# A change to a kernel

A Trainium2 kernel in Tile. Each change is traced through the code before it is run; then its result is given, and at the end why.

## The inputs

From the reference program:

~~~python
D_MODEL = 2048
BATCH = 1
SEQ = 512
DEPTH = 1
MIX_WIDTH = D_MODEL
DIFF_WIDTH = MIX_WIDTH // 2
MLA_WIDTH = MIX_WIDTH - DIFF_WIDTH
DH_DIFF = 64
DV_DIFF = 2 * DH_DIFF
H_DIFF = DIFF_WIDTH // DV_DIFF
QK_NOPE = 128
QK_ROPE = 64
QK_HEAD = QK_NOPE + QK_ROPE
V_MLA = 128
H_MLA = MLA_WIDTH // V_MLA
Q_LORA = 512
KV_LORA = 256
ROPE_THETA = 10000.0
D_FF = ((8 * D_MODEL + 3 * 256 - 1) // (3 * 256)) * 256
REL_BUCKETS = 32
REL_MAX_DIST = 128
Q_BLOCK = 128
EPS = 1e-6
Q_DIFF_COLS = H_DIFF * 2 * DH_DIFF
K_DIFF_COLS = H_DIFF * 2 * DH_DIFF
V_DIFF_COLS = H_DIFF * DV_DIFF
IN_COLS = Q_DIFF_COLS + K_DIFF_COLS + V_DIFF_COLS + Q_LORA + KV_LORA + QK_ROPE
kernel_name = "hybrid_diffattn_mla_adaln_encoder"
_drawn_inputs = setup_inputs
def setup_inputs(seed: int = 0) -> dict:
    key = jax.random.key(seed)
    ks = jax.random.split(key, 24)
    f32 = jnp.float32
    L = DEPTH
    def w(k, shape, fan_in, scale=1.0):
        return jax.random.normal(k, shape, f32) * (scale * fan_in ** -0.5)
    def gain(k, shape):
        return 1.0 + 0.02 * jax.random.normal(k, shape, f32)
    return {
        "x": jax.random.normal(ks[0], (BATCH, SEQ, D_MODEL), f32),
        "c": jax.random.normal(ks[1], (BATCH, D_MODEL), f32),
        "rel_bias": 0.5 * jax.random.normal(ks[2], (REL_BUCKETS, H_DIFF), f32),
        "w_ada": w(ks[3], (L, D_MODEL, 6 * D_MODEL), D_MODEL, 0.5),
        "b_ada": 0.1 * jax.random.normal(ks[4], (L, 6 * D_MODEL), f32),
        "g_norm1": gain(ks[5], (L, D_MODEL)),
        "w_in": w(ks[6], (L, D_MODEL, IN_COLS), D_MODEL),
        "g_q_diff": gain(ks[7], (L, DH_DIFF)),
        "g_k_diff": gain(ks[8], (L, DH_DIFF)),
        "lambda_vecs": 0.1 * jax.random.normal(ks[9], (L, 4, DH_DIFF), f32),
        "g_subln": gain(ks[10], (L, DV_DIFF)),
        "g_q_a": gain(ks[11], (L, Q_LORA)),
        "w_q_b": w(ks[12], (L, Q_LORA, H_MLA * QK_HEAD), Q_LORA),
        "g_kv_a": gain(ks[13], (L, KV_LORA)),
        "w_kv_b": w(ks[14], (L, KV_LORA, H_MLA * (QK_NOPE + V_MLA)), KV_LORA),
        "g_q_mla": gain(ks[15], (L, QK_HEAD)),
        "g_k_mla": gain(ks[16], (L, QK_HEAD)),
        "w_out": w(ks[17], (L, MIX_WIDTH, D_MODEL), MIX_WIDTH),
        "g_norm2": gain(ks[18], (L, D_MODEL)),
        "w_gate": w(ks[19], (L, D_MODEL, D_FF), D_MODEL),
        "w_up": w(ks[20], (L, D_MODEL, D_FF), D_MODEL),
        "w_down": w(ks[21], (L, D_FF, D_MODEL), D_FF),
    }
def setup_inputs(seed=0):
    import zlib
    import numpy as np
    out = dict(_drawn_inputs(seed))
    spreads = {}
    factors = {'rel_bias': 3.503,
     'g_norm1': 8.0,
     'g_q_diff': 8.0,
     'g_k_diff': 8.0,
     'lambda_vecs': 8.0,
     'g_subln': 24.239,
     'g_q_a': 8.0,
     'w_q_b': 3.462,
     'g_kv_a': 8.0,
     'g_q_mla': 8.0,
     'g_k_mla': 8.0,
     'g_norm2': 8.0}
    for name, (base, spread) in spreads.items():
        noise = np.random.default_rng([zlib.crc32(name.encode()), seed]).standard_normal(out[name].shape)
        drawn = base * np.exp(spread * noise) if base else spread * noise
        out[name] = __import__('jax').numpy.asarray(drawn.astype(out[name].dtype))
    for name, factor in factors.items():
        out[name] = (out[name] * factor).astype(out[name].dtype)
    return out
~~~

## The kernel

This version passes the check below.

~~~python
import math
from contextlib import ExitStack
import numpy as np
import concourse.bass as bass
import concourse.tile as tile
from concourse import mybir
from concourse._compat import with_exitstack
F32 = mybir.dt.float32
F32R = mybir.dt.float32r
AF = mybir.ActivationFunctionType
ALU = mybir.AluOpType
AX = mybir.AxisListType
PSUM = bass.MemoryType.PSUM
DRAM = bass.MemoryType.DRAM
P = 128
D = 2048
S = 512
NT = S // P
KC = D // P
H = 8
DFF = 5632
QL = 512
KVL = 256
ROPE = 64
NOPE = 128
QKH = 192
EPS = 1e-6
LAMBDA_INIT = 0.8 - 0.6 * math.exp(-0.3 * 0)
ORDERED = {mybir.EngineType.PE}
N_SLOTS = 45
FIRST = 4
BLOCKS = ((0, 2), (2, 2), (4, 4), (8, 4), (12, 4))
PARTS = (4, 4, 4, 4, 3, 3)
class Weights:
    def __init__(self, nc, pool, plan):
        self.nc, self.pool, self.plan = nc, pool, plan
        self.raw, self.parts, self.at = {}, {}, 0
        self.flip = 0
    def load(self, i):
        if i >= len(self.plan) or i in self.raw or i in self.parts:
            return
        _, shape, srcs, _ = self.plan[i]
        n = int(np.prod(shape))
        raw = self.pool.tile([P, 1024], F32, tag="raw", bufs=3, name="raw")
        if len(srcs.shape) == 3:
            self.nc.sync.dma_start(out=raw[:, :n].rearrange("p (k n) -> p k n", k=shape[0]), in_=srcs)
        else:
            rv = raw[:, :n].rearrange("p (k s n) -> p k s n", k=shape[0], s=3)
            for k in range(shape[0]):
                self.nc.sync.dma_start(out=rv[:, k], in_=srcs[:, k])
        self.raw[i] = raw
    def split(self, i):
        if i >= len(self.plan) or i in self.parts:
            return
        self.load(i)
        nc = self.nc
        _, shape, _, eng = self.plan[i]
        n = int(np.prod(shape))
        raw = self.raw.pop(i)
        hi = self.pool.tile([P, 1024], F32R, tag="hi", bufs=2, name="hi")
        lo = self.pool.tile([P, 1024], F32R, tag="lo", bufs=2, name="lo")
        nc.scalar.copy(out=hi[:, :n], in_=raw[:, :n])
        if eng == "alt":
            self.flip ^= 1
            eng = "dve" if self.flip else "pool"
        e = nc.vector if eng == "dve" else nc.gpsimd
        e.tensor_tensor(out=lo[:, :n], in0=raw[:, :n], in1=hi[:, :n].bitcast(F32), op=ALU.subtract)
        self.parts[i] = tuple(w[:, :n].rearrange("p (k n) -> p k n", k=shape[0]) for w in (hi, lo))
    def get(self, key):
        i = self.at
        assert self.plan[i][0] == key, (self.plan[i][0], key)
        self.at += 1
        self.split(i)
        self.load(i + 1)
        self.split(i + 1)
        self.load(i + 2)
        return self.parts.pop(i)
class Filler:
    def __init__(self, gen):
        self.gen, self.debt, self.done = gen, 0.0, False
    def run(self, us):
        self.debt += us
        while self.debt > 0 and not self.done:
            t = next(self.gen, None)
            if t is None:
                self.done = True
            elif t == 0:
                self.debt = 0
            else:
                self.debt -= t
    def until(self, cond):
        while not cond() and not self.done:
            if next(self.gen, None) is None:
                self.done = True
    def finish(self):
        self.until(lambda: False)
def weight_plan(a):
    w_in = a["w_in"][0]
    qkv = w_in[:, 0:3 * H * P].rearrange("(k p) (s n) -> p k s n", p=P, s=3)
    plan = []
    def rows(w, r0, nk, c0, n):
        return w[r0:r0 + nk * P, c0:c0 + n].rearrange("(k p) n -> p k n", p=P)
    def add_in(h, j):
        plan.append((("in", h, j), [2, 384], qkv[:, 2 * j:2 * j + 2, :, h * P:(h + 1) * P], "pool"))
    for k0, nk in BLOCKS:
        for h in range(FIRST):
            for j in range(k0 // 2, (k0 + nk) // 2):
                add_in(h, j)
    for h in range(FIRST, H):
        for j in range(KC // 2):
            add_in(h, j)
    c0 = 3 * H * P
    for i in range(2):
        for j in range(KC // 4):
            plan.append((("cq", i, j), [4, 256], rows(w_in, j * 512, 4, c0 + i * 256, 256), "pool"))
    for j in range(KC // 2):
        plan.append((("ckv", j), [2, 320], rows(w_in, j * 256, 2, c0 + QL, 320), "pool"))
    def add_out(b, j0, j1):
        for j in range(j0, j1):
            plan.append((("out", b, j), [2, 512], rows(a["w_out"][0], j * 256, 2, b * 512, 512), "alt"))
    for pr in range(4):
        for j in range(2):
            plan.append((("qb", pr, j), [2, 384], rows(a["w_q_b"][0], j * 256, 2, pr * 384, 384), "pool"))
        plan.append((("kvb", pr), [2, 512], rows(a["w_kv_b"][0], 0, 2, pr * 512, 512), "pool"))
        if pr == 1:
            add_out(2, 0, 4)
        elif pr == 3:
            add_out(3, 0, 4)
    add_out(0, 0, 8)
    add_out(1, 0, 8)
    add_out(2, 4, 8)
    add_out(3, 4, 8)
    def pair(j):
        for k4 in range(4):
            for n in ("gate", "up"):
                plan.append(((n, j, k4), [4, 256], rows(a["w_" + n][0], k4 * 512, 4, j * 256, 256), "alt"))
    j = 0
    pair(0)
    for i, n in enumerate(PARTS):
        for q in range(1, n):
            pair(j + q)
        if i + 1 < len(PARTS):
            pair(j + n)
        for b in range(4):
            for q in range(n):
                plan.append((("down", b, j + q), [2, 512], rows(a["w_down"][0], (j + q) * 256, 2, b * 512, 512),
                             "alt"))
        j += n
    return plan
@with_exitstack
def hybrid_layer(ctx, tc, a, out):
    nc = tc.nc
    act, dve, pool, pe, sp = nc.scalar, nc.vector, nc.gpsimd, nc.tensor, nc.sync
    w_ada = a["w_ada"][0].rearrange("(p q) n -> p q n", q=KC)
    b_ada = a["b_ada"]
    x = a["x"][0]
    const = ctx.enter_context(tc.tile_pool(name="const", bufs=1))
    big = ctx.enter_context(tc.tile_pool(name="big", bufs=1))
    wp = ctx.enter_context(tc.tile_pool(name="wp", bufs=1))
    psum = ctx.enter_context(tc.tile_pool(name="psum", bufs=4, space=PSUM))
    dram = ctx.enter_context(tc.tile_pool(name="dram", bufs=1, space=DRAM))
    W = Weights(nc, wp, weight_plan(a))
    def open_pool(name):
        p = tc.tile_pool(name=name, bufs=1, reuse_waits="tile")
        return p, p.__enter__()
    def close_pool(p):
        p[0].__exit__(None, None, None)
    def slot(name, dt=F32R):
        return big.tile([P, S], dt, tag="A", bufs=N_SLOTS, name=name)
    def bank(tag, name):
        return psum.tile([P, 512], F32, tag=tag, name=name)
    turn, spare = [0], ["tmp"]
    def next_tag():
        turn[0] ^= 1
        return "tmp" if turn[0] else "acc"
    def f(ap):
        return ap.bitcast(F32)
    def tsl(t):
        return slice(t * P, (t + 1) * P)
    def mm3(o, ah, al, bh, bl, start, stop):
        pe.matmul(o, ah, bh, start=start, stop=False)
        pe.matmul(o, al, bh, start=False, stop=False)
        pe.matmul(o, ah, bl, start=False, stop=stop)
    ident = const.tile([P, P], F32, name="ident")
    sp.dma_start(out=ident, in_=a["ident"])
    c_col = const.tile([P, KC], F32, name="c_col")
    sp.dma_start(out=c_col, in_=a["c"][0].rearrange("(p q) -> p q", q=KC))
    act.activation(c_col, c_col, AF.Silu)
    ones = const.tile([P, 1], F32, name="ones")
    dve.memset(ones, 1.0)
    ones_r = const.tile([P, P], F32R, name="ones_r")
    act.activation(ones_r, ident, AF.Identity, scale=0.0, bias=ones)
    mhalf = const.tile([P, 4 * NT], F32, name="mhalf")
    dve.memset(mhalf, -0.5)
    def rsqrt(dst, src, scale, eps=EPS):
        n = src.shape[-1]
        pool.tensor_scalar(out=dst, in0=src, scalar1=scale, scalar2=eps, op0=ALU.mult, op1=ALU.add)
        pool.tensor_tensor(out=dst, in0=dst, in1=mhalf[:, :n], op=ALU.pow)
    sh = open_pool("sh")
    st = open_pool("st")
    stage = st[1].tile([P, P], F32, name="stage")
    (C_G1, C_BSH1, C_BSC1, C_G2, C_BSH2, C_BSC2, C_SUB, C_GQ, C_GK, C_QM, C_KM, C_QA, C_KVA, N_SMALL) = (
        0, 16, 32, 48, 64, 80, 96, 97, 98, 99, 100, 101, 105, 107)
    small = const.tile([P, N_SMALL], F32, name="small")
    def rows(r, src, n):
        sp.dma_start(out=stage[r:r + n, :], in_=src.rearrange("(r n) -> r n", n=P))
    N_FIRST = 48
    rows(C_G1, a["g_norm1"][0], 16)
    rows(C_BSH1, b_ada[0, 0:2 * D], 32)
    def scol(c, n=1):
        return small[:, c:c + n]
    anti = const.tile([P, P], F32, name="anti")
    G1 = const.tile([P, KC], F32, name="G1")
    SH1 = const.tile([P, KC], F32, name="SH1")
    G2 = const.tile([P, KC], F32, name="G2")
    SH2 = const.tile([P, KC], F32, name="SH2")
    nlam = const.tile([P, 1], F32, name="nlam")
    vecd = dram.tile([H, 1024], F32, name="vecd")
    rowd = dram.tile([1, D], F32, name="rowd")
    def ada_sum(raws, accs, col0, width, nq, bias=None):
        acc = accs()
        if bias is not None:
            pool.memset(acc[:, :width], 0.0)
            sp.dma_start(out=acc[0:1, :width], in_=bias)
        for j in range(KC // nq):
            raw = raws()
            raw = raw[:, :nq * width].rearrange("p (q n) -> p q n", q=nq)
            sp.dma_start(out=raw, in_=w_ada[:, nq * j:nq * (j + 1), col0:col0 + width])
            for i in range(nq):
                q = nq * j + i
                if bias is None and q == 0:
                    dve.tensor_scalar(out=acc[:, :width], in0=raw[:, i, :width], scalar1=c_col[:, 0:1], scalar2=None,
                                      op0=ALU.mult)
                else:
                    dve.scalar_tensor_tensor(out=acc[:, :width], in0=raw[:, i, :width], scalar=c_col[:, q:q + 1],
                                             in1=acc[:, :width], op0=ALU.mult, op1=ALU.add)
            yield None
        yield acc
    def ada_scale_shift(raws, accs, p_scale, p_shift, k0, nk, G, SH, cg, cbs, cbh, wait, nq=None):
        ks = slice(k0, k0 + nk)
        sums = []
        for part in (p_scale, p_shift):
            acc = None
            for acc in ada_sum(raws, accs, part * D + k0 * P, nk * P, nq or 8 // nk):
                if acc is None:
                    yield None
            sums.append(acc)
        for _ in range(wait):
            yield None
        ps = bank(spare[0], "ps_ada")
        for i, acc in enumerate(sums):
            for m in range(nk):
                pe.matmul(ps[:, i * nk + m:i * nk + m + 1], acc[:, tsl(m)], ones, start=True, stop=True)
        dve.tensor_tensor(out=G[:, ks], in0=ps[:, 0:nk], in1=scol(cbs + k0, nk), op=ALU.add)
        dve.tensor_tensor(out=G[:, ks], in0=G[:, ks], in1=scol(cg + k0, nk), op=ALU.mult)
        dve.tensor_tensor(out=SH[:, ks], in0=ps[:, nk:2 * nk], in1=scol(cbh + k0, nk), op=ALU.add)
        yield None
    def ada_row(raws, accs, part, c0, width, nq, tag, emit):
        acc = None
        col0 = part * D + c0
        for acc in ada_sum(raws, accs, col0, width, nq, b_ada[0:1, col0:col0 + width]):
            if acc is None:
                yield None
        ah, al = accs(F32R), accs(F32R)
        act.copy(out=ah[:, :width], in_=acc[:, :width])
        dve.tensor_tensor(out=al[:, :width], in0=acc[:, :width], in1=f(ah)[:, :width], op=ALU.subtract)
        yield None
        ps = bank(tag or spare[0], "ps_row")
        pe.matmul(ps[:, :width], ones_r, ah[:, :width], start=True, stop=False)
        pe.matmul(ps[:, :width], ones_r, al[:, :width], start=False, stop=True)
        emit(ps[:, :width], c0, width)
        yield None
    def raws0():
        return st[1].tile([P, 1024], F32, tag="araw", bufs=5, name="araw")
    def accs0(dt=F32):
        return st[1].tile([P, 512], dt, tag="acc", bufs=4, name="adaacc")
    ssq1 = st[1].tile([P, NT, 4], F32, name="ssq1")
    rstd1 = st[1].tile([P, NT], F32, name="rstd1")
    xs = [[slot("xs", F32) for _ in range(4)] for _ in range(NT)]
    for t in range(NT):
        for b in range(4):
            sp.dma_start(out=xs[t][b], in_=x[t * P:(t + 1) * P, b * 512:(b + 1) * 512])
    ps = bank("tmp", "ps_small")
    pe.transpose(ps[:, :N_FIRST], stage[:N_FIRST, :], ident[:N_FIRST, :N_FIRST])
    dve.tensor_copy(out=small[:, :N_FIRST], in_=ps[:, :N_FIRST])
    dve.tensor_scalar(out=scol(C_BSC1, 16), in0=scol(C_BSC1, 16), scalar1=1.0, scalar2=None, op0=ALU.add)
    stage2 = st[1].tile([P, P], F32, name="stage2")
    def load_small():
        def rows(r, src, n):
            act.dma_start(out=stage2[r - N_FIRST:r - N_FIRST + n, :], in_=src.rearrange("(r n) -> r n", n=P))
        act.dma_start(out=anti, in_=a["anti"])
        rows(C_G2, a["g_norm2"][0], 16)
        rows(C_BSH2, b_ada[0, 3 * D:5 * D], 32)
        rows(C_SUB, a["g_subln"][0], 1)
        for r, g in ((C_GQ, "g_q_diff"), (C_GK, "g_k_diff")):
            act.dma_start(out=stage2[r - N_FIRST:r - N_FIRST + 1, :].rearrange("r (a b) -> r a b", a=2),
                         in_=a[g][0:1, :].unsqueeze(1).broadcast_to([1, 2, 64]))
        rows(C_QM, a["g_q_mla"][0, 0:NOPE], 1)
        rows(C_KM, a["g_k_mla"][0, 0:NOPE], 1)
        rows(C_QA, a["g_q_a"][0], 4)
        rows(C_KVA, a["g_kv_a"][0], 2)
    def use_small():
        n = N_SMALL - N_FIRST
        ps = bank(spare[0], "ps_small")
        pe.transpose(ps[:, :n], stage2[:n, :], ident[:n, :n])
        dve.tensor_copy(out=small[:, N_FIRST:], in_=ps[:, :n])
        for c, n, s1, op in ((C_BSC2, 16, 1.0, ALU.add), (C_SUB, 1, 1.0 - LAMBDA_INIT, ALU.mult),
                             (C_GQ, 1, 0.125, ALU.mult), (C_QM, 1, QKH ** -0.5, ALU.mult)):
            dve.tensor_scalar(out=scol(c, n), in0=scol(c, n), scalar1=s1, scalar2=None, op0=op)
    for t in range(NT):
        for b in range(4):
            sq = st[1].tile([P, 512], F32, tag="sq", bufs=2, name="sq1")
            act.activation(sq, xs[t][b], AF.Square, accum_out=ssq1[:, t, b:b + 1])
        dve.tensor_reduce(out=rstd1[:, t:t + 1], in_=ssq1[:, t, :], axis=AX.X, op=ALU.add)
        rsqrt(rstd1[:, t:t + 1], rstd1[:, t:t + 1], 1.0 / D)
        for b in range(4):
            dve.tensor_scalar(out=xs[t][b], in0=xs[t][b], scalar1=rstd1[:, t:t + 1], scalar2=None, op0=ALU.mult)
    xnT = []
    for kc in range(KC):
        ps = bank("tmp", "ps_x")
        for t in range(NT):
            pe.transpose(ps[:, tsl(t)], xs[t][kc // 4][:, tsl(kc % 4)], ident)
        xt = slot("xnT", F32)
        act.copy(out=xt, in_=ps)
        xnT.append(xt)
    hT = [None] * KC
    def modulation(k0, nk):
        yield from ada_scale_shift(raws0, accs0, 1, 0, k0, nk, G1, SH1, C_G1, C_BSC1, C_BSH1, 2)
        for kc in range(k0, k0 + nk):
            hh, hl = slot("hh"), slot("hl")
            xt = xnT[kc]
            dve.tensor_scalar(out=xt, in0=xt, scalar1=G1[:, kc:kc + 1], scalar2=SH1[:, kc:kc + 1],
                              op0=ALU.mult, op1=ALU.add)
            act.copy(out=hh, in_=xt)
            pool.tensor_tensor(out=hl, in0=xt, in1=f(hh), op=ALU.subtract)
            hT[kc] = (hh, hl)
            yield None
    def raw_tile(name="raw_in"):
        return sh[1].tile([P, 384], F32, tag="rin", bufs=16, name=name)
    def project(pss, lhs, width, chunks, k0=0, n=None, first=True, last=True, fine=False):
        n = len(lhs) if n is None else n
        kc = k0
        for key in chunks:
            wh, wl = W.get(key)
            nk = wh.shape[1]
            def mm(t, i):
                hh, hl = lhs[kc + i]
                mm3(pss[t][:, :width], hh[:, tsl(t)], hl[:, tsl(t)], wh[:, i], wl[:, i],
                    first and kc + i == k0, last and kc + i == k0 + n - 1)
            if kc + nk < k0 + n:
                for i in range(nk):
                    for t in range(NT):
                        mm(t, i)
                        if fine:
                            yield 3 * width * 0.000424
                    if not fine:
                        yield 12 * width * 0.000424
            else:
                for t in range(NT):
                    for i in range(nk):
                        mm(t, i)
                    if t % 2 or fine:
                        yield (1 if fine else 2) * 3 * nk * width * 0.000424
            kc += nk
    raw_in = {}
    def head_block(h, k0, nk, tag):
        pss = [bank(tag, "ps_in") for _ in range(NT)]
        yield from project(pss, hT, 384, [("in", h, j) for j in range(k0 // 2, (k0 + nk) // 2)], k0, nk)
        if k0 == 0:
            raw_in[h] = [raw_tile() for _ in range(NT)]
        for t in range(NT):
            if k0 == 0:
                act.copy(out=raw_in[h][t], in_=pss[t][:, :384])
            elif t % 2 and k0 + nk < KC:
                tm = st[1].tile([P, 512], F32, tag="sq", bufs=2, name="tm")[:, :384]
                act.copy(out=tm, in_=pss[t][:, :384])
                pool.tensor_tensor(out=raw_in[h][t], in0=raw_in[h][t], in1=tm, op=ALU.add)
            else:
                dve.tensor_tensor(out=raw_in[h][t], in0=raw_in[h][t], in1=pss[t][:, :384], op=ALU.add)
    def block(key, chunks, width):
        pss = [bank("acc", "ps_in") for _ in range(NT)]
        yield from project(pss, hT, width, chunks)
        while len(raw_in) >= FIRST:
            yield 0
        r = [raw_tile() for _ in range(NT)]
        for t in range(NT):
            act.copy(out=r[t][:, :width], in_=pss[t][:, :width])
        raw_in[key] = r
    for _ in modulation(*BLOCKS[0]):
        pass
    for i, (k0, nk) in enumerate(BLOCKS):
        final = i + 1 == len(BLOCKS)
        side = iter(()) if final else modulation(*BLOCKS[i + 1])
        steps = (16 + 4 + (0 if final else BLOCKS[i + 1][1])) / (FIRST * nk * 0.85)
        due = 0.0
        for h in range(1 if final else FIRST):
            tag = next_tag()
            spare[0] = "tmp" if tag == "acc" else "acc"
            for _ in head_block(h, k0, nk, tag):
                due += steps
                while due >= 1:
                    next(side, None)
                    due -= 1
        for _ in side:
            pass
        if i == 1:
            load_small()
        if i == 2:
            use_small()
    close_pool(st)
    wk = open_pool("wk")
    def t2(name):
        return wk[1].tile([P, S], F32R, tag="T2", bufs=n_t2, name=name)
    def p2(name):
        return wk[1].tile([P, S], F32, tag="P", bufs=n_p, name=name)
    def sm(n, tag, bufs=4):
        return const.tile([P, n], F32, tag=tag, bufs=bufs, name=tag)
    def at2(name):
        return wk[1].tile([P, S], F32R, tag=name, bufs=2, name=name)
    def dup_tile(name):
        return sh[1].tile([P, 2, 2, 64], F32, tag="dup", bufs=8, name=name)
    def split_v(src, own=False):
        vv = (wk if own else sh)[1].tile([P, 2, P], F32R, tag="v", bufs=2 if own else 8, name="v")
        act.copy(out=vv[:, 0, :], in_=src)
        dve.tensor_tensor(out=vv[:, 1, :], in0=src, in1=f(vv)[:, 0, :], op=ALU.subtract)
        return vv
    def split_t(ps, hi, lo, gain=None, r=slice(0, P)):
        if gain is None:
            act.copy(out=hi, in_=ps)
            dve.tensor_tensor(out=lo, in0=ps[r], in1=f(hi)[r], op=ALU.subtract)
        else:
            act.activation(hi, ps, AF.Copy, scale=small[:, gain:gain + 1])
            dve.scalar_tensor_tensor(out=lo, in0=ps[r], scalar=small[r, gain:gain + 1], in1=f(hi)[r],
                                     op0=ALU.mult, op1=ALU.subtract)
        return hi, lo
    def stacked(srcs, kind, new, gain=None, perm=None):
        ps = bank("tmp", "ps_" + kind)
        for t in range(NT):
            pe.transpose(ps[:, tsl(t)], srcs[t].rearrange("p a b -> p (a b)"), ident if perm is None else perm)
        hi = new(kind + "2")
        if kind == "q":
            return split_t(ps, hi, hi[64:128, :], gain, slice(64, 128))
        return split_t(ps, hi, new("kl")[0:64, :], gain, slice(0, 64))
    n_t2, n_p, n_sq = 6, 6, 384
    lv = slot("lv", F32)[:, :256].rearrange("p (a b) -> p a b", a=4)
    sp.dma_start(out=lv, in_=a["lambda_vecs"].broadcast_to([P, 4, 64]))
    le = sm(2, "le", 1)
    lp = slot("lp", F32)[:, :128].rearrange("p (a b) -> p a b", a=2)
    dve.tensor_tensor(out=lp, in0=lv[:, 0:4:2, :], in1=lv[:, 1:4:2, :], op=ALU.mult)
    dve.tensor_reduce(out=le, in_=lp, axis=AX.X, op=ALU.add)
    act.activation(le, le, AF.Exp)
    dve.tensor_tensor(out=nlam, in0=le[:, 1:2], in1=le[:, 0:1], op=ALU.subtract)
    dve.tensor_scalar(out=nlam, in0=nlam, scalar1=-LAMBDA_INIT, scalar2=None, op0=ALU.add)
    rb = slot("rb", F32)[0:32, :H]
    sp.dma_start(out=rb, in_=a["rel_bias"])
    for i in range(2):
        oh = slot("oh", F32)
        sp.dma_start(out=oh[0:32, :], in_=a["onehot"][:, i * 512:(i + 1) * 512])
        ps = bank("tmp", "ps_vec")
        pe.matmul(ps[0:H, :], rb, oh[0:32, :], start=True, stop=True)
        vec = slot("vec", F32)
        dve.tensor_copy(out=vec[0:H, :], in_=ps[0:H, :])
        sp.dma_start(out=vecd[:, i * 512:(i + 1) * 512], in_=vec[0:H, :])
    cs = slot("cs", F32)[:, :256].rearrange("p (t s n) -> p t s n", t=NT, s=2)
    sp.dma_start(out=cs, in_=a["rope"].rearrange("(t p) (s n) -> p t s n", p=P, s=2))
    tabs = []
    for i, g in enumerate(("g_q_mla", "g_k_mla")):
        gr = slot("gr", F32)[:, :64].rearrange("p (s n) -> p s n", s=2)
        sp.dma_start(out=gr, in_=a[g][0:1, NOPE:].rearrange("o (s n) -> o s n", s=2).broadcast_to([P, 2, 32]))
        if i == 0:
            pool.tensor_scalar(out=gr, in0=gr, scalar1=QKH ** -0.5, scalar2=None, op0=ALU.mult)
        tc_, ts_ = [sh[1].tile([P, NT, 2, 32], F32, tag="tab", bufs=4, name="tab") for _ in range(2)]
        for h2 in range(2):
            pool.tensor_tensor(out=tc_[:, :, h2, :], in0=cs[:, :, 0, :],
                               in1=gr[:, h2, :].unsqueeze(1).broadcast_to([P, NT, 32]), op=ALU.mult)
            pool.tensor_tensor(out=ts_[:, :, h2, :], in0=cs[:, :, 1, :],
                               in1=gr[:, 1 - h2, :].unsqueeze(1).broadcast_to([P, NT, 32]), op=ALU.mult)
        pool.tensor_scalar(out=ts_[:, :, 0, :], in0=ts_[:, :, 0, :], scalar1=-1.0, scalar2=None, op0=ALU.mult)
        tabs.append((tc_, ts_))
    mixT = [None] * KC
    def diff_norm(h):
        raw = raw_in.pop(h)
        ssq = sm(NT * 4, "ssq", 2)
        rs = sm(NT * 4, "rs", 2)
        for t in range(NT):
            sq = wk[1].tile([P, n_sq], F32, tag="sq", bufs=2, name="sq")[:, :256]
            act.activation(sq, raw[t][:, 0:256], AF.Square)
            dve.tensor_reduce(out=ssq[:, 4 * t:4 * t + 4], in_=sq.rearrange("p (a b) -> p a b", a=4), axis=AX.X,
                              op=ALU.add)
        rsqrt(rs, ssq, 1.0 / 64)
        qd, kd, v = [], [], []
        for t in range(NT):
            for which, dst in ((0, qd), (1, kd)):
                d = dup_tile("qd")
                src = raw[t][:, which * P:(which + 1) * P].rearrange("p (a b) -> p a b", a=2)
                r = rs[:, 4 * t + 2 * which:4 * t + 2 * which + 2]
                pool.tensor_tensor(out=d, in0=src.unsqueeze(2).broadcast_to([P, 2, 2, 64]),
                                   in1=r.unsqueeze(2).unsqueeze(3).broadcast_to([P, 2, 2, 64]), op=ALU.mult)
                dst.append(d)
            v.append(split_v(raw[t][:, 256:384]))
        return qd, kd, v
    strips = {}
    def load_strip(h):
        strip = wk[1].tile([P, 896], F32, tag="strip", bufs=1, name="strip")
        sp.dma_start(out=strip, in_=bass.AP(vecd.tensor, vecd.offset + h * 1024, [[1, P], [1, 896]]))
        return strip
    def diff_attention(h, qd, kd, v, after):
        strip = load_strip(h) if h == 0 else strips.pop(h)
        Q, K = [], []
        for c in range(2):
            Q.append(stacked([q[:, c] for q in qd], "q", t2, C_GQ, anti)[0])
            K.append(stacked([k[:, c] for k in kd], "k", t2, C_GK))
            yield
        st4, zT = {}, []
        def scores(qt):
            Pm = []
            stt = sm(4, "st")
            for c in range(2):
                ps = bank("tmp", "ps_s")
                pe.matmul(ps, Q[c][:, tsl(qt)], K[c][0], start=True, stop=False)
                pe.matmul(ps, Q[c][0:64, tsl(qt)], K[c][1], start=False, stop=True)
                pm = p2("pm")
                o = 384 - 128 * qt
                dve.tensor_tensor_reduce(out=pm, in0=ps, in1=strip[:, o:o + 512], scale=-1.0, scalar=3.0e38,
                                         op0=ALU.add, op1=ALU.min, accum_out=stt[:, c:c + 1])
                act.activation(pm, pm, AF.Exp, scale=-1.0, bias=stt[:, c:c + 1], accum_out=stt[:, 2 + c:3 + c])
                Pm.append(pm)
            cf = sm(2, "cf")
            dve.reciprocal(out=cf[:, 0:1], in_=stt[:, 3:4])
            dve.scalar_tensor_tensor(out=cf[:, 0:1], in0=cf[:, 0:1], scalar=stt[:, 2:3], in1=nlam,
                                     op0=ALU.mult, op1=ALU.mult)
            dve.scalar_tensor_tensor(out=cf[:, 1:2], in0=stt[:, 2:3], scalar=EPS, in1=stt[:, 2:3],
                                     op0=ALU.mult, op1=ALU.mult)
            dve.scalar_tensor_tensor(out=Pm[0], in0=Pm[1], scalar=cf[:, 0:1], in1=Pm[0],
                                     op0=ALU.mult, op1=ALU.add)
            st4[qt] = [Pm[0], cf]
        def trans(qt):
            ps = bank("tmp", "ps_aT")
            for kt in range(NT):
                pe.transpose(ps[:, tsl(kt)], st4[qt][0][:, tsl(kt)], ident)
            st4[qt] += split_t(ps, at2("aTh"), at2("aTl"))
        def values(qt):
            _, cf, ah, al = st4.pop(qt)
            pz = bank("tmp", "ps_z")
            for kt in range(NT):
                pe.matmul(pz[:, 0:256], ah[:, tsl(kt)], v[kt].rearrange("p a b -> p (a b)"), start=(kt == 0),
                          stop=False)
            for kt in range(NT):
                pe.matmul(pz[:, 0:128], al[:, tsl(kt)], v[kt][:, 0, :], start=False, stop=(kt == NT - 1))
            zb = wk[1].tile([P, P], F32, tag="zb", bufs=1, name="zb")
            act.copy(out=zb, in_=pz[:, 128:256])
            z = wk[1].tile([P, P], F32, tag="z", bufs=4, name="z")
            dve.tensor_tensor(out=z, in0=pz[:, 0:128], in1=zb, op=ALU.add)
            zs = sm(2, "zs")
            act.activation(zb, z, AF.Square, accum_out=zs[:, 0:1])
            pool.tensor_scalar(out=zs[:, 0:1], in0=zs[:, 0:1], scalar1=1.0 / P, scalar2=None, op0=ALU.mult)
            pool.tensor_tensor(out=zs[:, 0:1], in0=zs[:, 0:1], in1=cf[:, 1:2], op=ALU.add)
            pool.tensor_tensor(out=zs[:, 1:2], in0=zs[:, 0:1], in1=mhalf[:, 0:1], op=ALU.pow)
            pool.tensor_tensor(out=z, in0=z, in1=zs[:, 1:2].broadcast_to([P, P]), op=ALU.mult)
            zT.append(z)
        yield
        scores(0)
        yield
        scores(1)
        yield
        after()
        for qt in range(NT):
            trans(qt)
            if qt + 2 < NT:
                scores(qt + 2)
                if qt + 3 == NT and h + 1 < H:
                    strips[h + 1] = load_strip(h + 1)
            yield
            values(qt)
        yield
        yield
        def last():
            ps = bank("tmp", "ps_zT")
            for qt in range(NT):
                pe.transpose(ps[:, tsl(qt)], zT[qt], anti)
            mixT[h] = split_t(ps, slot("mh"), slot("ml"), C_SUB)
        tails.append(last)
    tails = []
    epsq = const.tile([P, NT], F32, name="epsq")
    sskpe = const.tile([P, NT], F32, name="sskpe")
    kpe = sh[1].tile([P, NT, 64], F32, name="kpe")
    latT = {}
    def rope(dst, src, tb, t, nh):
        tmp = sh[1].tile([P, 2, 2, 32], F32, tag="rt", bufs=1, name="rt")
        s4 = src.rearrange("p h (s n) -> p h s n", s=2)
        o4 = dst.rearrange("p h (s n) -> p h s n", s=2)
        for i in range(2):
            pool.tensor_tensor(out=tmp[:, :nh, i, :], in0=s4[:, :, 1 - i, :],
                               in1=tb[1][:, t, i, :].unsqueeze(1).broadcast_to([P, nh, 32]), op=ALU.mult)
        pool.tensor_tensor(out=o4, in0=s4, in1=tb[0][:, t].unsqueeze(1).broadcast_to([P, nh, 2, 32]), op=ALU.mult)
        pool.tensor_tensor(out=o4, in0=o4, in1=tmp[:, :nh], op=ALU.add)
    def latents():
        cqa, cqb, ckv = raw_in.pop("cq0"), raw_in.pop("cq1"), raw_in.pop("ckv")
        def ssq(src, dst):
            sq = wk[1].tile([P, n_sq], F32, tag="sq", bufs=2, name="sq")[:, :256]
            act.activation(sq[:, :src.shape[-1]], src, AF.Square, accum_out=dst)
        def columns(name, src, gains):
            for k in range(2):
                ps = bank("acc", "ps_l")
                for t in range(NT):
                    pe.transpose(ps[:, tsl(t)], src[t][:, tsl(k)], ident)
                latT[name].append(split_t(ps, slot(name + "h"), slot(name + "l"), gains + k))
                yield 0.44
        rkv = sm(NT, "rkv", 1)
        part = sm(NT, "cqpart", 1)
        for t in range(NT):
            ssq(ckv[t][:, :KVL], rkv[:, t:t + 1])
        rsqrt(rkv, rkv, 1.0 / KVL)
        for t in range(NT):
            pool.tensor_tensor(out=ckv[t][:, :KVL], in0=ckv[t][:, :KVL], in1=rkv[:, t:t + 1].broadcast_to([P, KVL]),
                               op=ALU.mult)
        latT["cq"], latT["ckv"] = [], []
        yield from columns("cq", cqa, C_QA)
        yield from columns("cq", cqb, C_QA + 2)
        yield from columns("ckv", ckv, C_KVA)
        for t in range(NT):
            ssq(cqa[t][:, :256], epsq[:, t:t + 1])
            ssq(cqb[t][:, :256], part[:, t:t + 1])
            ssq(ckv[t][:, KVL:KVL + ROPE], sskpe[:, t:t + 1])
            rope(kpe[:, t:t + 1, :], ckv[t][:, KVL:KVL + ROPE].unsqueeze(1), tabs[1], t, 1)
        pool.tensor_tensor(out=epsq, in0=epsq, in1=part, op=ALU.add)
        pool.tensor_scalar(out=epsq, in0=epsq, scalar1=EPS / QL, scalar2=EPS * EPS, op0=ALU.mult, op1=ALU.add)
    pairs = {}
    def mla_project(pr):
        pss = [bank("acc", "ps_in") for _ in range(NT)]
        yield from project(pss, latT["cq"], 384, [("qb", pr, 0), ("qb", pr, 1)], fine=True)
        qn, qp = [], []
        rs = sm(2 * NT, "rsq", 3)
        for t in range(NT):
            q = raw_tile("qm")
            dve.tensor_copy(out=q, in_=pss[t][:, :384])
            q = q.rearrange("p (h n) -> p h n", h=2)
            qn.append(q)
            d = dup_tile("qpe")
            rope(d[:, :, 0, :], q[:, :, NOPE:], tabs[0], t, 2)
            pool.tensor_copy(out=d[:, :, 1, :], in_=d[:, :, 0, :])
            qp.append(d)
        for t in range(NT):
            sq = wk[1].tile([P, n_sq], F32, tag="sq", bufs=2, name="sqm").rearrange("p (a b) -> p a b", a=2)
            act.activation(sq, qn[t], AF.Square)
            dve.tensor_reduce(out=rs[:, 2 * t:2 * t + 2], in_=sq, axis=AX.X, op=ALU.add)
        rs2 = rs.rearrange("p (t h) -> p t h", t=NT)
        pool.tensor_scalar(out=rs, in0=rs, scalar1=1.0 / QKH, scalar2=None, op0=ALU.mult)
        pool.tensor_tensor(out=rs2, in0=rs2, in1=epsq.unsqueeze(2).broadcast_to([P, NT, 2]), op=ALU.add)
        pool.tensor_tensor(out=rs, in0=rs, in1=mhalf[:, :2 * NT], op=ALU.pow)
        pss = [bank("acc", "ps_in") for _ in range(NT)]
        yield from project(pss, latT["ckv"], 512, [("kvb", pr)], fine=True)
        kn, kp, v = [], [], []
        rk = sm(2 * NT, "rsk", 2)
        for t in range(NT):
            pv = pss[t].rearrange("p (h s n) -> p h s n", h=2, s=2)
            sq = wk[1].tile([P, n_sq], F32, tag="sq", bufs=2, name="sqm")[:, :256].rearrange("p (a b) -> p a b", a=2)
            act.activation(sq, pv[:, :, 0, :], AF.Square)
            dve.tensor_reduce(out=rk[:, 2 * t:2 * t + 2], in_=sq, axis=AX.X, op=ALU.add)
            vr = sh[1].tile([P, 2, P], F32, tag="v", bufs=8, name="vr")
            act.copy(out=vr, in_=pv[:, :, 1, :])
            v.append(vr)
            k = raw_tile("kn")[:, :256].rearrange("p (h n) -> p h n", h=2)
            dve.tensor_copy(out=k, in_=pv[:, :, 0, :])
            kn.append(k)
        rk2 = rk.rearrange("p (t h) -> p t h", t=NT)
        pool.tensor_tensor(out=rk2, in0=rk2, in1=sskpe.unsqueeze(2).broadcast_to([P, NT, 2]), op=ALU.add)
        rsqrt(rk, rk, 1.0 / QKH)
        for t in range(NT):
            r = rk[:, 2 * t:2 * t + 2].unsqueeze(2)
            pool.tensor_tensor(out=kn[t], in0=kn[t], in1=r.broadcast_to([P, 2, P]), op=ALU.mult)
            d = dup_tile("kpt")
            pool.tensor_tensor(out=d, in0=kpe[:, t:t + 1, :].unsqueeze(1).broadcast_to([P, 2, 2, 64]),
                               in1=r.unsqueeze(3).broadcast_to([P, 2, 2, 64]), op=ALU.mult)
            kp.append(d)
        pairs[pr] = (qn, qp, kn, kp, v, rs)
    class MlaHead:
        def __init__(self, g):
            self.g, self.hh = g, g % 2
            self.qn, self.qp, self.kn, self.kp, self.v, self.rs = pairs[g // 2]
            self.P, self.vs, self.aT = [], [], []
        def operands(self, i):
            hh = self.hh
            if i < 2:
                srcs, gain, name = ((self.qn, C_QM, "qT"), (self.kn, C_KM, "kT"))[i]
                ps = bank("tmp", "ps_" + name)
                for t in range(NT):
                    pe.transpose(ps[:, tsl(t)], srcs[t][:, hh, :NOPE], ident)
                r = split_t(ps, t2(name + "h"), t2(name + "l"), gain)
                if i == 0:
                    self.qT = r
                else:
                    self.kT = r
            elif i == 2:
                self.qr, _ = stacked([q[:, hh] for q in self.qp], "q", slot)
            else:
                self.kr = stacked([k[:, hh] for k in self.kp], "k", slot)
        def scores(self, qt):
            qs = tsl(qt)
            ps = bank("tmp", "ps_s")
            mm3(ps, self.qT[0][:, qs], self.qT[1][:, qs], *self.kT, True, False)
            pe.matmul(ps, self.qr[:, qs], self.kr[0], start=False, stop=False)
            pe.matmul(ps, self.qr[0:64, qs], self.kr[1], start=False, stop=True)
            stt = sm(4, "st")
            dve.tensor_reduce(out=stt[:, 0:1], in_=ps, axis=AX.X, op=ALU.max, negate=True)
            pm = p2("pm")
            r = self.rs[:, 2 * qt + self.hh:2 * qt + self.hh + 1]
            dve.tensor_tensor(out=stt[:, 0:1], in0=stt[:, 0:1], in1=r, op=ALU.mult)
            act.activation(pm, ps, AF.Exp, scale=r, bias=stt[:, 0:1], accum_out=stt[:, 1:2])
            dve.reciprocal(out=stt[:, 2:3], in_=stt[:, 1:2])
            dve.tensor_scalar(out=pm, in0=pm, scalar1=stt[:, 2:3], scalar2=None, op0=ALU.mult)
            self.P.append(pm)
        def trans(self, kt):
            ps = bank("tmp", "ps_aT")
            for qt in range(NT):
                pe.transpose(ps[:, tsl(qt)], self.P[qt][:, tsl(kt)], ident)
            self.aT.append(split_t(ps, at2("aTh"), at2("aTl")))
            self.vs.append(split_v(self.v[kt][:, self.hh, :], True))
        def values(self, kt):
            if kt == 0:
                self.pz = bank("tmp", "ps_z")
            v = self.vs.pop(0)
            mm3(self.pz, v[:, 0, :], v[:, 1, :], *self.aT.pop(0), kt == 0, kt == NT - 1)
            if kt == NT - 1:
                mixT[H + self.g] = split_t(self.pz, slot("mh"), slot("ml"))
    def fill_diff():
        for h in range(1, FIRST):
            yield from head_block(h, *BLOCKS[-1], "acc")
            ready.add(h)
        for h in range(FIRST, H):
            yield from block(h, [("in", h, j) for j in range(KC // 2)], 384)
            ready.add(h)
        for i in range(2):
            yield from block(f"cq{i}", [("cq", i, j) for j in range(KC // 4)], 256)
        yield from block("ckv", [("ckv", j) for j in range(KC // 2)], KVL + ROPE)
        yield from latents()
        yield from mla_project(0)
    ready = {0}
    fill = Filler(fill_diff())
    def slot_of(dt=F32):
        return slot("ada", dt)
    def gate1():
        def emit(ps, c0, width):
            row = slot_of()
            dve.tensor_copy(out=row[0:1, :width], in_=ps[0:1, :])
            sp.dma_start(out=rowd[0:1, c0:c0 + width], in_=row[0:1, :width])
        for c0 in range(0, D, 512):
            yield from ada_row(slot_of, slot_of, 2, c0, 512, 1, "tmp", emit)
    g1 = gate1()
    cur = diff_norm(0)
    nxt = []
    for h in range(H):
        def after():
            if h + 1 < H:
                fill.until(lambda: h + 1 in ready)
                nxt.append(diff_norm(h + 1))
        for i, _ in enumerate(diff_attention(h, *cur, after)):
            fill.run(DIFF_FILL)
            for _ in range(2):
                next(g1, None)
            if i == 1 and len(tails) > 0:
                tails.pop(0)()
        if nxt:
            cur = nxt.pop()
    fill.finish()
    for _ in g1:
        pass
    while tails:
        tails.pop(0)()
    close_pool(wk)
    wk = open_pool("wkm")
    n_t2, n_p, n_sq = 8, 6, 384
    def out_half(b):
        pss = [bank("acc", "ps_o") for _ in range(NT)]
        yield from project(pss, mixT, 512, [("out", b, j) for j in range(4)], 0, H, last=(b > 1), fine=True)
        if b > 1:
            half[b] = [slot("half", F32) for _ in range(NT)]
            for t in range(NT):
                act.copy(out=half[b][t], in_=pss[t])
        else:
            half[b] = pss
    def fill_mla():
        for pr in range(1, 4):
            yield from mla_project(pr)
            if pr != 2:
                yield from out_half({1: 2, 3: 3}[pr])
            while pr not in started:
                yield 0
        yield from out_half(0)
    def second_modulation(raws, accs, k0, k1, nq):
        for k in range(k0, k1, 4):
            yield from ada_scale_shift(raws, accs, 4, 3, k, 4, G2, SH2, C_G2, C_BSC2, C_BSH2, 6, nq)
            G2_done[0] = k // 4 + 1
    half = {}
    G2_done = [0]
    spare[0] = "tmp"
    mod2 = second_modulation(slot_of, slot_of, 0, MOD_EARLY, 1)
    started = set()
    fill = Filler(fill_mla())
    heads = [MlaHead(0)]
    for i in range(4):
        heads[0].operands(i)
    for g in range(H + 1):
        cur = heads[g] if g < H else None
        prev = heads[g - 1] if g > 0 else None
        if g % 2 == 0:
            started.add(g // 2)
            fill.debt = 0.0
        for step in STEPS.split():
            kind, i = step[0], int(step[1:] or 0)
            if kind == "F":
                if g < H:
                    fill.run(MLA_FILL[g] / STEPS.count("F"))
                    next(mod2, None)
                    if i:
                        next(mod2, None)
            elif kind == "o":
                if g < H - 1:
                    if i == 0:
                        fill.until(lambda: (g + 1) // 2 in pairs)
                        heads.append(MlaHead(g + 1))
                    heads[g + 1].operands(i)
            elif kind == "s":
                if cur:
                    cur.scores(i)
            elif prev:
                (prev.trans if kind == "t" else prev.values)(i)
    fill.finish()
    close_pool(wk)
    close_pool(sh)
    fp = ctx.enter_context(tc.tile_pool(name="fp", bufs=1, reuse_waits="tile"))
    x1 = [[fp.tile([P, 512], F32, tag="x1", bufs=16, name="x1") for _ in range(4)] for _ in range(NT)]
    gt2 = fp.tile([P, D], F32, name="gt2")
    ssq2 = fp.tile([P, NT, 4], F32, name="ssq2")
    rstd2 = fp.tile([P, NT], F32, name="rstd2")
    rB = fp.tile([P, S], F32, name="rB")
    x1T = [None] * KC
    def tmp(name):
        return fp.tile([P, S], F32, tag="tmp", bufs=4, name=name)
    def raws2():
        return fp.tile([P, 1024], F32, tag="araw", bufs=3, name="araw")
    def accs2(dt=F32):
        return fp.tile([P, 512], dt, tag="adaacc", bufs=3, name="adaacc")
    wo = open_pool("wo")
    gt1 = wo[1].tile([P, D], F32, name="gt1")
    def residual(pss, b, t, gt):
        cs = slice(b * 512, (b + 1) * 512)
        tm = tmp("tm")
        dve.tensor_tensor(out=tm, in0=pss[t], in1=gt[:, cs], op=ALU.mult)
        dve.tensor_tensor(out=x1[t][b], in0=x1[t][b], in1=tm, op=ALU.add)
    def transposes(b, tag):
        pss = [bank(tag, "ps_xT") for _ in range(4)]
        for t in range(NT):
            for k in range(4):
                pe.transpose(pss[k][:, tsl(t)], x1[t][b][:, tsl(k)], ident)
        for k in range(4):
            s = slot("x1T", F32)
            act.copy(out=s, in_=pss[k])
            x1T[b * 4 + k] = s
    for _ in mod2:
        pass
    mod2 = second_modulation(raws2, accs2, MOD_EARLY, KC, 2)
    turn[0] = 1
    due = 0.0
    for b in range(4):
        tag = next_tag()
        spare[0] = "tmp" if tag == "acc" else "acc"
        if b == 0:
            assert tag == "acc"
            pss = half[0]
        else:
            pss = [bank(tag, "ps_o") for _ in range(NT)]
        j0 = 0 if b == 1 else 4
        for i, _ in enumerate(project(pss, mixT, 512, [("out", b, j) for j in range(j0, 8)], 2 * j0, KC - 2 * j0,
                                      first=(b > 0))):
            if b == 0 and i == 1:
                sp.dma_start(out=gt1, in_=rowd[0:1, :].broadcast_to([P, D]))
            if b == 0 and i < 8:
                for t in range(2 * (i % 2), 2 * (i % 2) + 2):
                    sp.dma_start(out=x1[t][i // 2], in_=x[t * P:(t + 1) * P, i // 2 * 512:(i // 2 + 1) * 512])
            if b == 1 and i % 2 and i < 16:
                b2, t = 2 + i // 8, i % 8 // 2
                pool.tensor_tensor(out=half[b2][t], in0=half[b2][t], in1=gt1[:, b2 * 512:(b2 + 1) * 512], op=ALU.mult)
                pool.tensor_tensor(out=x1[t][b2], in0=x1[t][b2], in1=half[b2][t], op=ALU.add)
            due += MOD_PACE[b]
            while due >= 1:
                due -= 1
                next(mod2, None)
            if i == 2 and b > 0:
                transposes(b - 1, spare[0])
        for t in range(NT):
            residual(pss, b, t, gt1)
            sq = tmp("sq")
            act.activation(sq, x1[t][b], AF.Square, accum_out=ssq2[:, t, b:b + 1])
            if b == 3:
                dve.tensor_reduce(out=rstd2[:, t:t + 1], in_=ssq2[:, t, :], axis=AX.X, op=ALU.add)
                rsqrt(rstd2[:, t:t + 1], rstd2[:, t:t + 1], 1.0 / D)
    while G2_done[0] < 3:
        next(mod2)
    transposes(3, tag)
    ps = bank(spare[0], "ps_r")
    for t in range(NT):
        pe.matmul(ps[:, tsl(t)], rstd2[:, t:t + 1].broadcast_to([P, P]), ident, start=True, stop=True)
        act.copy(out=rB[:, tsl(t)], in_=ps[:, tsl(t)])
    h2T = [None] * KC
    def second_norm(k0):
        while G2_done[0] <= k0 // 4:
            next(mod2)
        for kc in range(k0, k0 + 4):
            xt = x1T[kc]
            dve.scalar_tensor_tensor(out=xt, in0=xt, scalar=G2[:, kc:kc + 1], in1=rB, op0=ALU.mult, op1=ALU.mult)
            hh, hl = slot("h2h"), slot("h2l")
            act.activation(hh, xt, AF.Identity, bias=SH2[:, kc:kc + 1])
            dve.scalar_tensor_tensor(out=hl, in0=xt, scalar=SH2[:, kc:kc + 1], in1=f(hh), op0=ALU.add,
                                     op1=ALU.subtract)
            h2T[kc] = (hh, hl)
    second_norm(0)
    close_pool(wo)
    ax = ctx.enter_context(tc.tile_pool(name="ax", bufs=1, reuse_waits="tile"))
    def gate2():
        def emit(ps, c0, width):
            dve.tensor_copy(out=gt2[:, c0:c0 + width], in_=ps)
        for c0 in range(0, D, 512):
            yield from ada_row(raws2, accs2, 5, c0, 512, 2, None, emit)
    def gate_up(j, extra, side=iter(())):
        tag = next_tag()
        spare[0] = "tmp" if tag == "acc" else "acc"
        pg = [bank(tag, "ps_g") for _ in range(2)]
        pu = [bank(tag, "ps_u") for _ in range(2)]
        for k4 in range(4):
            for n, pp in (("gate", pg), ("up", pu)):
                wh, wl = W.get((n, j, k4))
                if n == "gate" and j == 0 and k4 < 3:
                    second_norm(4 * k4 + 4)
                for i in range(4):
                    kc = k4 * 4 + i
                    hh, hl = h2T[kc]
                    for m in range(2):
                        mm3(pp[m], wh[:, i, tsl(m)], wl[:, i, tsl(m)], hh, hl, kc == 0, kc == KC - 1)
                    if i % 2 and G2_done[0] < 4:
                        next(mod2, None)
                if G2_done[0] == 4:
                    next(side, None)
        r = []
        for m in range(2):
            sg = tmp("sg")
            act.activation(sg, pg[m], AF.Silu)
            dve.tensor_tensor(out=sg, in0=sg, in1=pu[m], op=ALU.mult)
            if extra:
                ah, al = [ax.tile([P, S], F32R, tag="ax", bufs=8, name="ax") for _ in range(2)]
            else:
                ah, al = slot("ah"), slot("al")
            act.copy(out=ah, in_=sg)
            dve.tensor_tensor(out=al, in0=sg, in1=f(ah), op=ALU.subtract)
            r.append((ah, al))
        return r
    def down(j0, acts, last):
        for b in range(4):
            tag = next_tag()
            pss = [bank(tag, "ps_d") for _ in range(NT)]
            for _ in project(pss, acts, 512, [("down", b, j0 + q) for q in range(len(acts) // 2)]):
                pass
            for t in range(NT):
                residual(pss, b, t, gt2)
                if last:
                    sp.dma_start(out=out[0, t * P:(t + 1) * P, b * 512:(b + 1) * 512], in_=x1[t][b])
    side = gate2()
    j = 0
    pend = gate_up(0, True, side)
    for i, n in enumerate(PARTS):
        acts = pend
        for q in range(1, n):
            acts = acts + gate_up(j + q, False, side)
        for _ in side:
            pass
        if i + 1 < len(PARTS):
            pend = gate_up(j + n, True)
        down(j, acts, i + 1 == len(PARTS))
        j += n
DIFF_FILL = 2.8
MOD_EARLY = 8
MOD_PACE = (0.5, 1.2, 1.2, 1.2)
STEPS = "s0 F t0 F1 t1 s1 v0 F t2 F1 v1 t3 s2 F v2 F1 o0 v3 o1 F o2 o3 s3 F1"
MLA_FILL = (16, 18, 16, 0, 16, 18, 12, 12)
_INS = ["x", "c", "rel_bias", "w_ada", "b_ada", "g_norm1", "w_in", "g_q_diff", "g_k_diff", "lambda_vecs", "g_subln",
        "g_q_a", "w_q_b", "g_kv_a", "w_kv_b", "g_q_mla", "g_k_mla", "w_out", "g_norm2", "w_gate", "w_up", "w_down"]
def _constants():
    rel = np.arange(1024) - 511
    n = np.abs(rel)
    bucket = np.zeros(1024, np.int64)
    for i, first in enumerate((1, 2, 3, 4, 5, 6, 7, 8, 12, 16, 23, 32, 46, 64, 91)):
        bucket[n >= first] = i + 1
    bucket[rel > 0] += 16
    onehot = (np.arange(32)[:, None] == bucket[None, :]).astype(np.float32)
    inv = np.float32(1.0) / np.float32(10000.0) ** (np.arange(0, ROPE, 2, dtype=np.float32) / np.float32(ROPE))
    inv[[5, 27]] = np.nextafter(inv[[5, 27]], np.float32(0))
    ang = (np.arange(S, dtype=np.float32)[:, None] * inv[None, :]).astype(np.float64)
    rope = np.concatenate([np.cos(ang), np.sin(ang)], axis=1).astype(np.float32)
    return {"ident": np.eye(P, dtype=np.float32), "anti": np.eye(P, dtype=np.float32)[::-1].copy(), "onehot": onehot, "rope": rope}
def kernel(**inputs):
    import concourse.bacc as _bacc
    from concourse.bass_utils import run_bass_kernel_spmd as _run
    nc = _bacc.Bacc("TRN2", target_bir_lowering=False, num_devices=1)
    arrays, aps = {}, {}
    given = {n: np.ascontiguousarray(inputs[n]) for n in _INS}
    given.update(_constants())
    for name, v in given.items():
        arrays[f"in_{name}_dram"] = v
        aps[name] = nc.dram_tensor(f"in_{name}_dram", v.shape, mybir.dt.from_np(v.dtype), kind="ExternalInput").ap()
    out = nc.dram_tensor("out_0_dram", (1, S, D), F32, kind="ExternalOutput").ap()
    with tile.TileContext(nc) as tc:
        with tc.manual_schedule(engines=ORDERED):
            hybrid_layer(tc, aps, out)
    r = _run(nc, [arrays], core_ids=[0])
    return r.results[0]["out_0_dram"]
~~~

## The check

Each version is built for the chip and then run in the instruction-level simulator with its race detector on. The run must end, and the outputs must be finite and agree with the reference within bounds. A version can fail by a data race, a semaphore race, a deadlock, NaN or inf, wrong values, a read of memory that it has not written, or a refusal by the build. The simulator fills memory that was never written with NaN and refuses most reads of bytes that still belong to an earlier tile. Tile gives a tile its slot at its first write; tiles of one tag take their slots in the order in which the code first writes them, while other ready work may be reordered; a deadlock over slots is found when the kernel is built. The race detector takes semaphore waits and drains, with what follows from them, as order. Queue order serves between TensorE's matmuls and transposes, except in the row-tile case below; on another engine it does not order a compute instruction's write after an earlier compute instruction's read, whatever the distance. It also counts as data races, when nothing orders them, two engines on one PSUM bank and 32-partition quadrant, reads included; two matmuls from different row tiles of one tiling mode into one bank and quadrant; and two Pool instructions in which different Q7 cores both read or both write the same 16 partitions, the cores being counted from each operand's start partition. A wait on an engine's compute instruction covers its earlier compute instructions. Most reads of SBUF or PSUM bytes last written under another tensor's name are refused, padding included.

## Change 1, to the kernel above

~~~diff
--- before.py
+++ after.py
@@ -833,7 +833,6 @@
     gt2 = fp.tile([P, D], F32, name="gt2")
     ssq2 = fp.tile([P, NT, 4], F32, name="ssq2")
     rstd2 = fp.tile([P, NT], F32, name="rstd2")
-    rB = fp.tile([P, S], F32, name="rB")
     x1T = [None] * KC
     def tmp(name):
         return fp.tile([P, S], F32, tag="tmp", bufs=4, name=name)
@@ -901,7 +900,7 @@
     ps = bank(spare[0], "ps_r")
     for t in range(NT):
         pe.matmul(ps[:, tsl(t)], rstd2[:, t:t + 1].broadcast_to([P, P]), ident, start=True, stop=True)
-        act.copy(out=rB[:, tsl(t)], in_=ps[:, tsl(t)])
+    rB = ps
     h2T = [None] * KC
     def second_norm(k0):
         while G2_done[0] <= k0 // 4:
~~~

### Trace

1. The diff, hunk by hunk.
 - Hunk 1 drops `rB`, a [128, 512] fp32 SBUF tile of pool `fp` (2 KiB per partition).
 - Hunk 2 drops four `act.copy` evacuations and binds `rB = ps`. The PSUM tile "ps_r" of tag `spare[0]` is now the `in1` of the first `scalar_tensor_tensor` for each `kc` in `second_norm`. Each PSUM tag has 4 slots of one bank.

2. Operand legality. `second_norm` has `in0=xt` in SBUF slot "A", `scalar=G2[:, kc:kc + 1]` in SBUF, and `in1=rB` in PSUM. The Trainium skill's PSUM page lets a VectorE instruction take at most one tensor input from PSUM, and only one is there. The dtype is fp32 and the output is SBUF. Four matmuls write all 512 columns, so every element read has a writer under this name. Legality closes.

3. Which tag holds "ps_r"? `turn[0] = 1` precedes the loop. For b=0 `next_tag` gives "acc", for b=1 "tmp", for b=2 "acc", for b=3 "tmp" with `spare[0]` = "acc". `transposes(3, tag)` takes four "tmp" banks. `ps = bank(spare[0], "ps_r")` takes one "acc" slot.

4. What requests "acc" next? `gate_up(0, True, side)` calls `next_tag()`: turn goes 1 to 0, giving "acc", and `spare[0]` becomes "tmp". Then `pg` is two "acc" tiles and `pu` two more. First writes in order are ps_r, pg[0], pg[1], pu[0], pu[1], which is five tiles over four slots. The pg and pu tiles stay live until `act.activation(sg, pg[m], AF.Silu)` and the multiply by `pu[m]`, after k4=3. So pu[1] can only have the bank of ps_r.

5. When is ps_r released? After its last reader. `second_norm(4 * k4 + 4)` runs for k4 = 0, 1, 2, so the last call is `second_norm(12)`, reading rB for kc 12..15. Before the change the last reader was the fourth `act.copy`, with no dependence on later work. Is the new last reader able to run without anything behind pu[1] in the PE stream? It needs `G2[:, 12:16]`, so the producer has to be placed.

6. Counting mod2. One `ada_scale_shift` with nq=2 yields 8 for scale, 8 for shift, 6 waits, and 1 after the matmuls: 23. The second mod2 covers k=8 and k=12. The `ps_ada` matmuls of k=12 are issued in call 46. Project yields: b=0 has 4 chunks of nk=2, three giving 2 yields and the last 2, so 8; b=1 has 8 chunks, 16; b=2 and b=3 give 8 each. Calls: 8 × 0.5 = 4, then 32 × 1.2 = 38.4, so 42 in total. `while G2_done[0] < 3` adds none, because call 24 already set it to 3.

7. Calls inside `gate_up(0)`. At k4=0, "gate": `second_norm(4)` needs only G2_done above 1. Then i=1 and i=3 make calls 43 and 44. At k4=0, "up": i=0 writes pu[0], then pu[1]; i=1 makes call 45 and i=3 makes call 46, which issues the k=12 matmuls. These stand behind the first write of pu[1] in program order.

8. Could PE take them earlier? `ORDERED = {mybir.EngineType.PE}` with `tc.manual_schedule(engines=ORDERED)` keeps PE in written order. The chain is a cycle:
 - pu[1]'s first matmul waits for the release of ps_r.
 - The release waits for the DVE reads at kc 12..15.
 - Those reads wait for `G2[:, 12:16]`, computed from `ps_ada` of k=12.
 - The `ps_ada` matmuls wait on PE behind pu[1].
 The dependence on G2 is real data, so no reordering on DVE or ACT undoes it.

9. Remaining places. `rB` has no other reader than `second_norm`. The removed SBUF tile only frees space. The bank of ps_r is written by PE and read only by DVE, with the RAW dependence tracked by Tile, so a collision is not seen. "tmp" tiles for `ps_ada` are free once transposes(3) is evacuated, so they add nothing. Closing `wo` concerns gt1 only.

10. Weighing. The values would be right if the kernel ran, since the copy was exact. The slot cycle comes first and holds on every schedule: five "acc" tiles over four banks, with the oldest held until work that sits behind the fifth on ordered PE. The forecast is a slot deadlock, found when the kernel is built.

Verdict before the run: it deadlocks (chance of passing: 3 in 100).

### Result

The version deadlocked.

~~~text
DeadlockException: Deadlock detected!
Tile adaacc_10440 (needed by I-10442, InstTensorCopy from kernel.py::265) is waiting for a slot of tag 'adaacc' (without tag= or offset=, a tile's tag is its name) of pool 'fp' (bufs=3); all of that tag's slots are held by adaacc_10127, adaacc_9524, adaacc_9687.
Tile araw_10613 (needed by I-10614, InstDMACopy from kernel.py::228) is waiting for a slot of tag 'araw' (without tag= or offset=, a tile's tag is its name) of pool 'fp' (bufs=3); all of that tag's slots are held by araw_10511, araw_10545, araw_10579.
Tile ps_u_9984 (needed by I-10044, InstMatmult from kernel.py::181) is waiting for a slot of tag 'acc' of pool 'psum' (bufs=4); all of that tag's slots are held by ps_g_9981, ps_g_9982, ps_r_9952, ps_u_9983.
Tile hi_10077 (needed by I-10079, InstTensorCopy from kernel.py::62) is waiting for a slot of tag 'hi' (without tag= or offset=, a tile's tag is its name) of pool 'wp' (bufs=2); all of that tag's slots are held by hi_10035, hi_9985.
Tile raw_10172 (needed by I-10173, InstDMACopy from kernel.py::46) is waiting for a slot of tag 'raw' (without tag= or offset=, a tile's tag is its name) of pool 'wp' (bufs=3); all of that tag's slots are held by raw_10039, raw_10081, raw_10138.
If the tiles on a line above must be live at the same time, raise bufs= for their tag or give some of them another tag.
  line 1010, in kernel: with tile.TileContext(nc) as tc:
~~~

## Trying a fix

Steps 4 and 8 found this. The third line of the message, for ps_u_9984, names all four 'acc' holders: ps_g_9981, ps_g_9982, ps_u_9983 and ps_r_9952, so `ps_r` must hold a bank of the other tag while `gate_up(0)` accumulates.

~~~diff
--- before.py
+++ after.py
@@ -898,5 +898,5 @@
         next(mod2)
     transposes(3, tag)
-    ps = bank(spare[0], "ps_r")
+    ps = bank(tag, "ps_r")
     for t in range(NT):
         pe.matmul(ps[:, tsl(t)], rstd2[:, t:t + 1].broadcast_to([P, P]), ident, start=True, stop=True)
~~~

`tag` is still "tmp" here, so `gate_up(0)` has all four "acc" banks. `ps_r` follows the four `ps_xT` tiles, whose `act.copy` readers need only slots that earlier matmuls free. The k=12 `ps_ada` takes another "tmp" bank. `gate_up(1)` wants four "tmp" banks, but `second_norm(12)`, the last reader, depends only on work ahead of it. The new risk is PE waiting on the `ps_xT` copies, which closes no cycle. Chance of passing: 93 in 100.

The patched version passed the check.

The run confirms that the cycle is gone with `ps_r` in "tmp" and that no other fault shows; the patched version was not run on a chip. The patch cures the fault and keeps the whole change. It gives up the first `ps_r` write's independence from the `ps_xT` copies of `transposes(3, tag)`. The `ps_u_9984` entry is the message's fourth line, not "the third line". "must hold" is too strong: finishing `mod2` before `gate_up(0)` would also put the k=12 matmuls ahead of pu[1], which is untested.

## Why change 1 failed

The deciding rule is that a PSUM bank returns to its tag after the last read of its tile, while PE issues in written order. The release is Tile's rule; the four banks and the order come from the code: `bufs=4` of pool `psum`, and `ORDERED` passed to `tc.manual_schedule`. Before the change the four `act.copy` ended the reads of ps_r without needing any later PE work, which protected the lines of `gate_up(0)`. The adaacc, araw, hi and raw entries are likely consequences.

On a chip. The build stops while the instructions are being ordered, so no program exists and nothing reaches a chip.

The trace in hindsight. Step 4 found the fifth "acc" tile, and steps 6 to 8 turned it into a cycle. The recount agrees with them: 23 calls per modulation block, 42 calls before `gate_up(0)`, and the k=12 matmuls in call 46. Steps 4, 6, 7 and 8 decide the case and hold. The failing run bears out the holders, and the patched version, which moves ps_r alone, passes. No second fault was named. That the values would be right if it ran was open in the failing version; the patched version, which also keeps `rB = ps`, supports it.

To carry over. When a copied-out PSUM tile is instead read in place, find its new last reader and count every tile of its tag first written before then. Check whether that reader needs work that must come behind the tile that waits for the slot, such as a PE instruction kept in written order.
